# A change to a kernel

A Trainium2 kernel in Tile. Each change is traced through the code before it is run; then its result is given, and at the end why.

## The inputs

From the reference program:

~~~python
D_MODEL = 1024
BATCH = 1
SEQ = 256
DEPTH = 1
CHUNK = 64
EPS = 1e-6
RWKV_HEAD = 64
RWKV_HEADS = 8
RWKV_WIDTH = RWKV_HEADS * RWKV_HEAD
DECAY_LORA = 64
ICLR_LORA = 64
GATE_LORA = 128
GN_EPS = 64e-5
MLSTM_HEADS = 4
MLSTM_DK = 64
MLSTM_DV = 128
MLSTM_QK = MLSTM_HEADS * MLSTM_DK
MLSTM_WIDTH = MLSTM_HEADS * MLSTM_DV
CONV_WIDTH = 4
GATE_SOFTCAP = 15.0
MIX_WIDTH = RWKV_WIDTH + MLSTM_WIDTH
RWKV_COLS = 3 * RWKV_WIDTH + DECAY_LORA + ICLR_LORA + GATE_LORA
MLSTM_COLS = 2 * MLSTM_QK + 2 * MLSTM_WIDTH + 2 * MLSTM_HEADS
IN_COLS = RWKV_COLS + MLSTM_COLS
N_GROUPS = 4
EXPERTS_PER_GROUP = 8
N_EXPERTS = N_GROUPS * EXPERTS_PER_GROUP
TOP_K = 2
D_EXPERT = 256
DEPTH_2 = 2
N_EVEN = (DEPTH_2 + 1) // 2
N_ODD = DEPTH_2 // 2
GLA_HEADS = 4
GLA_DK = 64
GLA_DV = 128
GLA_RANK = 16
GLA_TAU = 16.0
GLA_CHUNK = 64
GLA_QK = GLA_HEADS * GLA_DK
GLA_V = GLA_HEADS * GLA_DV
SWA_HEADS = 8
SWA_KV_HEADS = 2
SWA_HEAD_DIM = 64
SWA_GROUP = SWA_HEADS // SWA_KV_HEADS
WINDOW = 128
def setup_inputs(seed=0):
    out = dict(first_inputs(seed))
    for name, value in second_inputs(seed + 1).items():
        if name != "x":
            out[name + "_2"] = value
    return out
def setup_inputs(seed=0):
    import zlib
    import numpy as np
    out = dict(_drawn_inputs(seed))
    spreads = {}
    factors = {'ada_b': 4.535,
     'mix_norm_w': 8.0,
     'rwkv_w_up': 25.304,
     'rwkv_k_k': 200.0,
     'rwkv_k_a': 4.478,
     'rwkv_gn_w': 64.0,
     'rwkv_gn_b': 200.0,
     'mlstm_conv_b': 200.0,
     'mlstm_i_b': 64.0,
     'mlstm_hn_w': 64.0,
     'ffn_norm_w': 34.528,
     'moe_b_group': 64.0,
     'moe_b_router': 64.0,
     'final_norm_w': 2.718,
     'gla_b_gate_2': 8.0,
     'gla_norm_w_2': 23.933,
     'attn_sinks_2': 200.0,
     'rwkv_w0': 8.0,
     'mlstm_conv_w': 8.0,
     'mlstm_f_b': 8.0,
     'ada_b_2': 2.956,
     'rel_bias_2': 20.594,
     'pool_scale_2': 5.947}
    for name, (base, spread) in spreads.items():
        noise = np.random.default_rng([zlib.crc32(name.encode()), seed]).standard_normal(out[name].shape)
        drawn = base * np.exp(spread * noise) if base else spread * noise
        out[name] = __import__('jax').numpy.asarray(drawn.astype(out[name].dtype))
    for name, factor in factors.items():
        out[name] = (out[name] * factor).astype(out[name].dtype)
    return out
~~~

## The kernel

This version passes the check below. Parts that the changes do not touch are left out, as marked.

~~~python
from contextlib import ExitStack
import numpy as np
import concourse.bass as bass
import concourse.tile as tile
from concourse import mybir
from concourse._compat import with_exitstack
F32 = mybir.dt.float32
F32R = mybir.dt.float32r
BF16 = mybir.dt.bfloat16
U32 = mybir.dt.uint32
I32 = mybir.dt.int32
AF = mybir.ActivationFunctionType
# ... lines 13 to 16 left out
D = 1024
EPS = 1e-6
GN_EPS = 64e-5
DECAY = float(np.exp(-0.5))
NEG = -1e30
LEVELS = (16, 32)
NWSLOT = 8
NSPLIT = 3
# ... lines 25 to 37 stand in the diff
for _n, _r in VEC_ROWS:
    VEC_OFF[_n] = _o
    _o += _r
assert _o <= 128
def shape_constants():
    parts = []
    off = {}
    def put(name, a):
# ... lines 46 to 49 left out
        parts.append(full)
# ... lines 51 to 53 left out
    same = (i[:, None] // 64 == i[None, :] // 64).astype(np.float32)
    put("hsel", (i[:, None] // 64 == np.arange(2)[None, :]).astype(np.float32))
    put("late", np.zeros((128, 0)))
# ... lines 57 to 92 left out
NEARLY, NCONST = COFF["late"][0], COFF["pool"][0]
class Net:
    def __init__(self, ctx, tc, I, const, out, dbg=None):
        self.tc, self.nc, self.I, self.out = tc, tc.nc, I, out
        self.dbg = dbg or {}
        self.cpool = ctx.enter_context(tc.tile_pool(name="const", bufs=1))
        self.wpool = ctx.enter_context(tc.tile_pool(name="wslots", bufs=NWSLOT))
        self.spool = ctx.enter_context(tc.tile_pool(name="wsplit", bufs=NSPLIT))
        self.tpool = ctx.enter_context(tc.tile_pool(name="work", bufs=NT4))
        self.mpool = ctx.enter_context(tc.tile_pool(name="misc", bufs=2))
        self.psum = ctx.enter_context(tc.tile_pool(name="psum", bufs=1, space=PSUM))
        self.dpool = ctx.enter_context(tc.tile_pool(name="scratch", bufs=1, space=bass.MemoryType.DRAM))
# ... lines 105 to 108 left out
        self.urgent, self.even = ("mg", "r"), False
    def mm(self, out, lhsT, rhs, **kw):
        n = 1
        for d in out.shape[1:]:
            n *= d
        self.now += max(n * (4 if rhs.dtype == F32 else 1) / 2400.0, 0.055) * self.mm_scale
        self.nc.tensor.matmul(out, lhsT, rhs, **kw)
    def later(self, name, gen, lane=0):
        self.lanes[lane].append((name, gen))
    def step(self, lane):
        name, gen = self.lanes[lane][0]
        if next(gen, None) is None:
            self.done.add(name)
            self.lanes[lane].pop(0)
    def mark(self, s):
        if "marks" in self.dbg:
            self.dbg["marks"].append((round(self.now, 1), round(self.loaded, 1), s))
# ... lines 126 to 147 left out
        return self.tc.high_priority(offset=n)
    def dump(self, name, t, idx=None):
        if name in self.dbg:
            d = self.dbg[name]
            self.nc.gpsimd.dma_start(d if idx is None else d[idx], t)
# ... lines 153 to 155 left out
    def ps(self, name, tag="mm"):
        return self.psum.tile([128, 512], F32, name=name, tag=tag, bufs={"mm": 7, "ada": 1}[tag])
    def t4(self, name, dt=F32):
        return self.tpool.tile([128, 1024], dt, name=name, tag="t4")
    def t1(self, name, n=256, dt=F32, bufs=2):
        return self.mpool.tile([128, n], dt, name=name, tag=f"t{n}", bufs=bufs)
# ... lines 162 to 174 left out
        h = self.spool.tile([128, 1024], F32R, name="wh", tag="wh")
# ... lines 176 to 187 left out
        nc, I = self.nc, self.I
# ... lines 189 to 220 left out
        nc, I = self.nc, self.I
# ... lines 222 to 247 left out
    def setup_vectors(self):
# ... lines 249 to 252 left out
        self.vcol = cp.tile([128, 128], F32, name="vcol")
        nc.vector.tensor_copy(self.vcol, p[:, :128])
        self.ident_r = cp.tile([128, 128], F32R, name="ident_r")
        nc.vector.tensor_copy(self.ident_r, self.c("ident"))
        self.omu = cp.tile([128, 14], F32, name="omu")
        o = VEC_OFF["rwkv_mu"]
        nc.vector.tensor_scalar(self.omu, self.vcol[:, o:o + 14], -1.0, 1.0, op0=ALU.mult, op1=ALU.add)
        o = VEC_OFF["rwkv_k_a"]
        self.oka = cp.tile([128, 4], F32, name="oka")
        nc.vector.tensor_scalar(self.oka, self.vcol[:, o:o + 4], -1.0, 1.0, op0=ALU.mult, op1=ALU.add)
    def rsqrt(self, out, v):
        self.nc.gpsimd.tensor_tensor(out, v, self.mhalf.to_broadcast(list(v.shape)), op=ALU.pow)
    def head_rsqrt(self, sq, prep, between=None):
        nc = self.nc
        p = self.ps("phs")
        for hp in range(4):
            for a in range(2):
                o = a * 8 + 2 * hp
                self.mm(p[:, o:o + 2], sq[:, hp * T + a * 128:hp * T + a * 128 + 128], self.c("hsel"),
                                 start=True, stop=True)
        v = self.mpool.tile([128, 16], F32, name="hv", tag="hv")
        prep(v, p[:, :16])
        r = self.mpool.tile([128, 16], F32, name="hr", tag="hr")
        self.rsqrt(r, v)
# ... lines 277 to 279 left out
    def tok_bcast(self, r, width):
# ... lines 281 to 283 left out
        nc.vector.tensor_copy(rb.rearrange("p (u w) -> p u w", w=width), r[:, :, None].to_broadcast([128, n, width]))
# ... lines 285 to 298 left out
    def ada_steps(self, which, srcs, rows, name, out):
        nc = self.nc
        acc = self.ps("pada", "ada")
        for k in range(8):
            w = self.ada_load(srcs, k)
            for j in range(4):
                nc.tensor.matmul(acc[32 * j:32 * j + 32, :], self.csil[:, which, k:k + 1].to_broadcast([128, 32]),
# ... lines 306 to 310 left out
        self.ada_cols(acc, rows, name, out)
        yield 2.9
    def ada_cols(self, p, rows, name, out):
# ... lines 314 to 317 left out
        m = out["m"] = self.cpool.tile([128, 16], F32, name=name)
# ... lines 319 to 336 left out
    def ada_vector(self, which, srcs, rows, name, out):
        nc = self.nc
        acc = None
        for k in range(8):
            w = self.ada_load(srcs, k)
            acc = w if acc is None else acc
            self.used(False)
            ck = self.csil[:, which, k:k + 1]
            for h in range(2):
                s = slice(h * 1024, (h + 1) * 1024)
                if k == 0:
                    nc.vector.tensor_scalar(acc[:, s], w[:, s], ck, None, op0=ALU.mult)
                else:
                    nc.vector.scalar_tensor_tensor(acc[:, s], w[:, s], ck, acc[:, s], op0=ALU.mult, op1=ALU.add)
            yield 2.9
        p = self.ps("pada", "ada")
# ... lines 353 to 368 stand in the diff
        self.nc.vector.scalar_tensor_tensor(sc, m[:, 8:16], 1.0, self.vcol[:, o:o + 8], op0=ALU.add, op1=ALU.mult)
        return sc
    def ss(self):
        return self.mpool.tile([128, 2, 2], F32, name="ss", tag="ss")
    def squares(self, ss, a, c, x):
        junk = self.t4("junk")
        self.nc.scalar.activation(junk[:, :x.shape[1]], x, AF.Square, accum_out=ss[:, c, a:a + 1])
        if c == 0:
            self.first_half(ss[:, 0, a:a + 1])
    def first_half(self, v):
        self.nc.vector.tensor_scalar(v, v, 1.0 / D, EPS, op0=ALU.mult, op1=ALU.add)
    def rstd(self, ss, a):
        v = self.mpool.tile([128, 1], F32, name="msq", tag="msq")
        self.nc.vector.scalar_tensor_tensor(v, ss[:, 1, a:a + 1], 1.0 / D, ss[:, 0, a:a + 1], op0=ALU.mult, op1=ALU.add)
        r = self.mpool.tile([128, 1], F32, name="rstd", tag="rstd", bufs=4)
        self.rsqrt(r, v)
        return r
    def normed(self, ss):
        xn = [self.t4("xn") for _ in range(2)]
        for a in range(2):
            self.nc.vector.tensor_scalar(xn[a], self.x[:, a], self.rstd(ss, a), None, op0=ALU.mult)
        return xn
    def turn(self, xn):
        banks = [self.ps("ptr") for _ in range(4)]
        for a in range(2):
            for k in range(8):
                self.nc.tensor.transpose(banks[k // 2][:, (k % 2) * T + a * 128:(k % 2) * T + a * 128 + 128],
                                         xn[a][:, k * 128:(k + 1) * 128], self.c("ident"))
        return banks
    def modulate(self, banks, scale, shift, parts=True):
        nc = self.nc
        H = []
        late = None
        def low(hT, hh, hl, sl):
            nc.vector.tensor_sub(hl[:, sl], hT[:, sl], hh[:, sl])
        for b, p in enumerate(banks):
            if b % 2 == 0:
                hT = self.t4("hT")
                hh, hl = (self.t4("hh", F32R), self.t4("hl", F32R)) if parts else (None, None)
                H.append((hT, hh, hl))
            o = (b % 2) * 512
            k = 2 * b
            nc.vector.tensor_scalar(hT[:, o:o + T], p[:, 0:T], scale[:, k:k + 1], shift[:, k:k + 1],
                                    op0=ALU.mult, op1=ALU.add)
            nc.scalar.activation(hT[:, o + T:o + 512], p[:, T:512], AF.Identity, scale=scale[:, k + 1:k + 2],
                                 bias=shift[:, k + 1:k + 2])
            if parts:
                sl = slice(o, o + 512)
                nc.scalar.copy(hh[:, sl], hT[:, sl])
                if late:
                    low(*late)
                late = (hT, hh, hl, sl)
        if late:
            low(*late)
        return H
    def norm_T(self, ss, scale, shift):
        with self.hi():
            return self.modulate(self.turn(self.normed(ss)), scale, shift)
    def cols(self, W, c0, n, perm=None, kcs=range(8)):
        self.jobs.append(self.col_pieces(W, c0, n, perm, kcs))
# ... lines 429 to 441 left out
    def ahead(self, n=1):
        while len(self.pieces) < n and self.jobs:
            p = next(self.jobs[0], None)
            if p is None:
                self.jobs.pop(0)
            else:
                self.pieces.append(p)
# ... lines 449 to 454 left out
        for _ in range(n // 128):
# ... lines 456 to 483 left out
    def all(gen):
        for _ in gen:
            pass
# ... lines 487 to 504 left out
    def rwkv_prep(self, H, S):
# ... lines 506 to 516 left out
        for _ in range(4):
            next(kg)
        self.fill(0)
        def up(w, rhs, evac, name):
# ... lines 521 to 541 left out
        ku, sq = self.t4("ku"), self.t4("sq")
# ... lines 543 to 547 left out
        nc.scalar.activation(eLx, csx, AF.Exp, scale=-DECAY)
        nc.scalar.activation(eN, cs, AF.Exp, scale=DECAY)
        nc.scalar.activation(eL, cs, AF.Exp, scale=-DECAY)
# ... lines 551 to 580 left out
        def gate():
# ... lines 582 to 598 left out
    def rwkv_core(self, S):
# ... lines 600 to 632 left out
        def chores():
# ... lines 634 to 722 left out
        for li, lev in enumerate(LEVELS):
# ... lines 724 to 730 left out
            for cp in range(2):
                half = slice(cp * 512, (cp + 1) * 512)
# ... lines 733 to 739 left out
        for _ in chore:
# ... lines 741 to 811 left out
            p = self.ps("py")
# ... lines 813 to 851 left out
    def split_act(self, t):
        h, l = self.t4("yh", F32R), self.t4("yl", F32R)
        for b in range(2):
            s = slice(b * 512, (b + 1) * 512)
            self.nc.scalar.copy(h[:, s], t[:, s])
            self.nc.vector.tensor_sub(l[:, s], t[:, s], h[:, s])
        return (t, h, l)
    def rwkv_out(self, S, Y):
        nc = self.nc
        yc, sq = self.t4("yc"), self.t4("ysq")
# ... lines 862 to 892 left out
    def mlstm_qk(self, H, S):
        nc = self.nc
        qk = S["qk"] = self.t4("qk")
        def conv(b, p):
            for i in range(2):
# ... lines 898 to 900 left out
                nc.scalar.activation(qk[:, s], u, AF.Identity, scale=self.vec("mlstm_conv_w", 12 + ch),
                                     bias=self.vec("mlstm_conv_b", ch))
# ... lines 903 to 917 left out
    def mlstm_core(self, S):
# ... lines 919 to 926 left out
        nc.scalar.activation(th, gt, AF.Tanh, scale=1.0 / 15.0)
# ... lines 928 to 932 left out
        nc.scalar.activation(e, ab, AF.Exp, scale=-1.0)
# ... lines 934 to 950 left out
        at = m("ga", 4)
# ... lines 952 to 969 left out
        nc.scalar.activation(em, mt, AF.Exp, scale=-1.0)
        yield 0.2
        pden = self.ps("pden")
        nt, sq = self.t4("nt"), self.t4("nsq")
        for hp in range(2):
            num = self.ps("pnum")
            pb = self.ps("pgb")
            for i in range(2):
                self.mm(pb[:, i * T:(i + 1) * T], self.c("ident")[0:4, 2 * hp + i:2 * hp + i + 1].to_broadcast([4, 128]),
                                 ngr, start=True, stop=True)
            sc = {}
            for i in range(2):
# ... lines 982 to 984 left out
                ps_ = sc[i] = self.ps("psc")
# ... lines 986 to 988 left out
            for i in range(2):
# ... lines 990 to 992 left out
                nc.vector.scalar_tensor_tensor(de[:, 0:T], pb[:, i * T:(i + 1) * T], at[:, 0, h:h + 1],
                                               self.c("negmask"), op0=ALU.add, op1=ALU.min)
                nc.vector.scalar_tensor_tensor(de[:, T:T + 128], pb[:, i * T + 128:(i + 1) * T], at[:, 1, h:h + 1],
                                               self.c("negmask")[:, 0:128], op0=ALU.add, op1=ALU.min)
                nc.scalar.activation(de, de, AF.Exp)
                nc.vector.tensor_mul(pm, de, sc[i][:, 0:384])
# ... lines 999 to 1012 left out
            nc.scalar.copy(nt[:, s], num)
            nc.scalar.activation(sq[:, s], nt[:, s], AF.Square)
        p = self.ps("pms")
        for h in range(4):
            for a in range(2):
                o = a * 4 + h
                self.mm(p[:, o:o + 1], sq[:, h * T + a * 128:h * T + a * 128 + 128], self.ones[:, 0:1],
                                 start=True, stop=True)
        yield 1.0
        qd = self.mpool.tile([128, 8], F32, name="qd", tag="qd", bufs=1)
# ... lines 1023 to 1025 left out
        q2 = self.mpool.tile([128, 8], F32, name="q2", tag="q2", bufs=1)
        nc.vector.scalar_tensor_tensor(q2, qd, EPS, qd, op0=ALU.mult, op1=ALU.mult)
        vv = self.mpool.tile([128, 8], F32, name="vv", tag="vv", bufs=1)
        nc.vector.scalar_tensor_tensor(vv, p[:, 0:8], 1.0 / 128, q2, op0=ALU.mult, op1=ALU.add)
        r = self.mpool.tile([128, 8], F32, name="rr", tag="rr", bufs=1)
        self.rsqrt(r, vv)
# ... lines 1032 to 1042 left out
        S["parts"] = self.split_act(out)
    def add_gated(self, banks, c, ss=None):
        nc = self.nc
        cols = slice(c * 512, (c + 1) * 512)
        t = self.t4("res")
        for a in range(2):
            nc.vector.tensor_mul(t[:, a * 512:(a + 1) * 512], banks[a], self.gate[:, cols])
        for a in range(2):
            nc.vector.tensor_add(self.x[:, a, cols], self.x[:, a, cols], t[:, a * 512:(a + 1) * 512])
            if ss is not None:
                self.squares(ss, a, c, self.x[:, a, cols])
    def out_proj_half(self, W, H, half, banks, start, ss=None):
        for c in range(2):
            self.cols(W, c * 512, 512, kcs=range(4 * half, 4 * half + 4))
        for c in range(2):
            if start:
                banks[c] = [self.ps("po") for _ in range(2)]
# ... lines 1060 to 1069 stand in the diff
        self.wgr = cp.tile([128, 8, 36], F32, name="wgr")
        small(self.wgr[:, :, 0:4], I["moe_w_group"][0].rearrange("(p j) n -> p j n", j=8))
        small(self.wgr[:, :, 4:36], I["moe_w_router"][0].rearrange("(p j) n -> p j n", j=8))
        self.bgr = cp.tile([128, 36], F32, name="bgr")
        small(self.bgr[:, 0:4], I["moe_b_group"].to_broadcast([128, 4]))
        small(self.bgr[:, 4:36], I["moe_b_router"].to_broadcast([128, 32]))
        self.fnw = cp.tile([128, 8], F32, name="fnw")
        small(self.fnw, I["ffn_norm_w"].rearrange("o (p j) -> p (o j)", j=8))
    def route(self, ss, scale, shift):
        nc = self.nc
        S = dict(scale=scale, shift=shift)
        cp = self.mpool
        small = lambda n, *shape, dt=F32: cp.tile([128, *shape], dt, name=n, tag=n, bufs=1)
# ... lines 1083 to 1085 left out
        for a in range(2):
            nc.vector.tensor_scalar(xp[a].rearrange("t (j p) -> t j p", j=8),
                                    self.x[:, a].rearrange("t (p j) -> t j p", j=8), self.rstd(ss, a), None, op0=ALU.mult)
        banks = self.turn(xp)
        hT = S["hT"] = [h[0] for h in self.modulate(banks, scale, shift, parts=False)]
        xh = S["xh"] = [self.t4("xph", F32R) for _ in range(2)]
        xl = S["xl"] = [self.t4("xpl", F32R) for _ in range(2)]
        for a in range(2):
            nc.scalar.copy(xh[a], xp[a])
            nc.gpsimd.tensor_tensor(xl[a], xp[a], xh[a], op=ALU.subtract)
# ... lines 1096 to 1101 left out
        nc.vector.tensor_add(lg, p[:, :72].rearrange("p (a n) -> p a n", a=2),
                             self.bgr[:, None, :].to_broadcast([128, 2, 36]))
# ... lines 1104 to 1115 left out
        for a in range(2):
            nc.scalar.activation(ex[:, a], lg[:, a, 0:4], AF.Exp, bias=ngm[:, a], accum_out=gs[:, a])
        io = self.c("iota32")
        oh = small("goh", 2, 4)
        nc.vector.tensor_tensor(oh, io[:, None, 0:4].to_broadcast([128, 2, 4]), gi.to_broadcast([128, 2, 4]),
                                op=ALU.is_equal)
        me = small("me", 2, 4, 8)
        nc.vector.tensor_mul(me, lg[:, :, 4:36].rearrange("p a (g e) -> p a g e", g=4),
                             oh[:, :, :, None].to_broadcast([128, 2, 4, 8]))
        sel = small("sel", 2, 8)
        nc.vector.tensor_reduce(sel, me.rearrange("p a g e -> p a e g"), axis=AX.X, op=ALU.add)
# ... lines 1127 to 1133 left out
        nc.gpsimd.tensor_tensor(d, m2[:, :, 1:2], m2[:, :, 0:1], op=ALU.subtract)
        w8 = small("w8", 2, 2, 8)
        nc.vector.tensor_tensor(w8, io[:, None, None, 0:8].to_broadcast([128, 2, 2, 8]),
                                ei[:, :, :, None].to_broadcast([128, 2, 2, 8]), op=ALU.is_equal)
# ... lines 1138 to 1140 left out
        ohb = oh[:, :, :, None].to_broadcast([128, 2, 4, 8])
        nc.vector.tensor_mul(B.rearrange("p a (g e) -> p a g e", g=4), b8[:, :, None, :].to_broadcast([128, 2, 4, 8]), ohb)
# ... lines 1143 to 1149 left out
        nc.vector.scalar_tensor_tensor(wt[:, :, 0:1], e1, 1.0, gs, op0=ALU.add, op1=ALU.mult)
        pos = S["pos"] = small("pos", 2, 32)
        nc.vector.scalar_tensor_tensor(pos, p[:, :64].rearrange("p (a e) -> p a e", a=2), 1.0, B,
                                       op0=ALU.add, op1=ALU.mult)
        nc.vector.tensor_scalar(pos, pos, -1.0, None, op0=ALU.add)
        OH = S["OH"] = [self.t4("OH", F32R) for _ in range(2)]
        def one_hot(e0, n):
            for a in range(2):
                nc.vector.tensor_tensor(OH[a][:, e0 * 32:(e0 + n) * 32].rearrange("p (e s) -> p e s", s=32),
                                        self.c("slots")[:, None, :].to_broadcast([128, n, 32]),
                                        pos[:, a, e0:e0 + n, None].to_broadcast([128, n, 32]), op=ALU.is_equal)
# ... lines 1161 to 1165 left out
        nc.vector.tensor_mul(w8, w8, wt[:, :, :, None].to_broadcast([128, 2, 2, 8]))
        nc.vector.tensor_add(b8, w8[:, :, 0], w8[:, :, 1])
        cw = S["cw"] = small("cw", 2, 32)
        nc.vector.tensor_mul(cw.rearrange("p a (g e) -> p a g e", g=4), b8[:, :, None, :].to_broadcast([128, 2, 4, 8]), ohb)
# ... lines 1170 to 1172 left out
    def gather(self, S, g):
        xg = [self.t4("xg") for _ in range(2)]
        cols = slice(g * 128, g * 128 + 256)
        for jp in range(4):
# ... lines 1177 to 1185 left out
            for i in range(2):
                j = 2 * jp + i
                o = xg[j // 4][:, (j % 4) * 256:(j % 4 + 1) * 256]
                sc, sh = S["scale"][:, j:j + 1], S["shift"][:, j:j + 1]
# ... lines 1190 to 1194 left out
    def slot_weights(self, S):
# ... lines 1196 to 1222 left out
        fi = S["flag"] = self.mpool.tile([1, 1], I32, name="ofl", tag="ofl", bufs=1)
        nc.vector.tensor_scalar(fi, m1, CAP - 0.5, None, op0=ALU.is_gt)
        yield
    def overflow(self, S, gate):
        nc, tc, I = self.nc, self.tc, self.I
        mp = self.mpool
        pos, cw = S["pos"], S["cw"]
        fl = nc.values_load(S["flag"][0:1, 0:1], engines=mybir.ALL_ENGINES, min_val=0, max_val=1)
        with tc.If(fl != 0):
            co = mp.tile([128, 2, 32], F32, name="cwo", tag="cwo", bufs=1)
# ... lines 1233 to 1238 left out
            pg, pT, py = (self.ps(n) for n in ("pog", "poT", "poy"))
            t = self.t4("ovt")
            with tc.For_i(0, 32, 1) as e:
# ... lines 1242 to 1252 left out
                cc = mp.tile([128, 1, 2], F32, name="ccol", tag="occ", bufs=1)
                nc.gpsimd.dma_start(cc, cd[bass.ds(e, 1)].rearrange("o p a -> p o a"))
                for a in range(2):
# ... lines 1256 to 1261 left out
                    sg, act, aT = t[:, 0:256], t[:, 256:512], t[:, 512:768]
# ... lines 1263 to 1268 left out
                    nc.scalar.copy(aT, pT[:, 0:256])
                    for c in range(2):
                        for k in range(2):
                            self.mm(py, aT[:, k * 128:(k + 1) * 128],
# ... lines 1273 to 1275 left out
                        nc.vector.tensor_add(yo[a][:, s], yo[a][:, s], py)
            for a in range(2):
                nc.vector.tensor_mul(yo[a], yo[a], gate)
                nc.vector.tensor_add(self.x[:, a], self.x[:, a], yo[a])
    def moe_order(self):
        for g in range(9):
            for ep in range(2):
                if g < 8:
                    for e in (4 * g + 2 * ep, 4 * g + 2 * ep + 1):
                        yield "gate", e
                        yield "up", e
                if g > 0 and ep == 0:
                    for e in range(4 * g - 4, 4 * g):
                        yield "down", e
    def moe_loads(self):
        nc, I = self.nc, self.I
        self.moe_w, self.moe_free = {}, NWSLOT
        for n, (kind, e) in enumerate(self.moe_order()):
            spare = 0 <= n - NWSLOT < MOE_AHEAD
# ... lines 1295 to 1297 left out
            src = W.rearrange("(k p) n -> p k n", p=128) if kind == "down" else \
                W.rearrange("(h p j) n -> p h (j n)", h=1, j=8)
            if spare:
# ... lines 1301 to 1304 left out
                for h in range(2):
                    v = src[:, h] if kind == "down" else src[:, 0, h * 1024:(h + 1) * 1024]
                    nc.sync.dma_start(w[h], v)
            else:
                w = self.slot()
                self.moe_free -= 1
                if kind == "down":
# ... lines 1312 to 1316 left out
            yield
    def moe_use(self, kind, e, half):
        w, spare = self.moe_w[kind, e]
        return w[half]
    def moe_done(self, *keys):
        for k in keys:
            self.moe_free += not self.moe_w.pop(k)[1]
# ... lines 1324 to 1343 stand in the diff
            nc.vector.tensor_mul(t, sg, p[:, 0:256])
            nc.vector.tensor_mul(t, t, p[:, 256:512])
            return t
        def down(g, t):
            pT = self.ps("paT")
            for k in range(2):
# ... lines 1350 to 1367 stand in the diff
                for a in range(2):
# ... lines 1369 to 1396 stand in the diff
    def attn_consts(self):
        nc, I = self.nc, self.I
        cp = self.cpool
        self.sink = cp.tile([128, 8], F32, name="sink")
        nc.gpsimd.dma_start(self.sink, I["attn_sinks_2"].to_broadcast([128, 8]))
        self.wglr = cp.tile([128, 8, 16], F32, name="wglr")
        nc.gpsimd.dma_start(self.wglr, I["attn_w_in_2"][0].rearrange("(k p) n -> p k n", p=128)[:, :, 1536:1552])
        self.wgg = cp.tile([16, 256], F32, name="wgg")
        nc.gpsimd.dma_start(self.wgg, I["gla_w_gate_2"][0])
        self.gmask = cp.tile([128, 64], I32, name="gmask")
        nc.vector.tensor_copy(self.gmask, self.c("gla_mask"))
        rb = cp.tile([32, 8], F32, name="relb")
        nc.gpsimd.dma_start(rb, I["rel_bias_2"])
        yield
        p = self.ps("prb")
        self.mm(p[:, 0:8], self.c("buckets")[0:32, :], rb, start=True, stop=True)
        bv = cp.tile([128, 8], F32, name="bvec")
        nc.vector.tensor_copy(bv, p[:, 0:8])
        rows = self.t4("brow")
        nc.gpsimd.memset(rows[0:8, 0:384], NEG)
        p = self.ps("prr")
        self.mm(p[0:8, 0:128], bv, self.c("ident_rev"), start=True, stop=True)
        nc.vector.tensor_copy(rows[0:8, 128:256], p[0:8, 0:128])
        brow = self.dpool.tile([8, 384], F32, name="brow_d")
        nc.gpsimd.dma_start(brow, rows[0:8, 0:384])
        yield
        self.bias_d = self.dpool.tile([2, 128, 1024], F32, name="bias_d")
        for i in range(2):
            f = self.t4("bflip")
            src = bass.AP(tensor=brow.tensor, offset=brow.offset + 4 * i * 384, ap=[[1, 128], [384, 4], [1, 256]])
            nc.gpsimd.dma_start(f.rearrange("p (h k) -> p h k", h=4), src)
            yield
            t = self.t4("bias")
            for j in range(2):
                p = self.ps("pbf")
                self.mm(p, self.c("ident_rev"), f[:, j * 512:(j + 1) * 512], start=True, stop=True)
                nc.scalar.copy(t[:, j * 512:(j + 1) * 512], p)
            nc.gpsimd.dma_start(self.bias_d[i], t)
    def load_bias(self):
        t = [self.t4("bias") for _ in range(2)]
        for i in range(2):
            self.nc.gpsimd.dma_start(t[i], self.bias_d[i])
        return t
    def attn_in(self, H, S):
        nc, I = self.nc, self.I
# ... lines 1442 to 1462 left out
        for i in range(2):
            s = slice(i * T, (i + 1) * T)
            nc.vector.tensor_scalar(z[:, s], p[:, s], self.vec("gla_b_gate_2", i), None, op0=ALU.add)
        nc.scalar.activation(ab, z, AF.Abs)
        nc.scalar.activation(ab, ab, AF.Exp, scale=-1.0)
        nc.scalar.activation(ab, ab, AF.Ln, bias=1.0)
        nc.vector.scalar_tensor_tensor(lf, z, 0.0, ab, op0=ALU.min, op1=ALU.subtract)
        for i in range(2):
            s = slice(i * T, (i + 1) * T)
            nc.vector.tensor_tensor_scan(cs[:, s], self.c("reset64"), lf[:, s], 0.0, op0=ALU.mult, op1=ALU.add)
        te = self.t4("ge")
        eb, enb = te[:, 0:512], te[:, 512:1024]
        nc.scalar.activation(eb, cs, AF.Exp, scale=1.0 / 16)
        nc.scalar.activation(enb, cs, AF.Exp, scale=-1.0 / 16)
        c3 = lambda t: t.rearrange("p (u s) -> p u s", s=64)
        ed = z
        nc.vector.tensor_sub(c3(ed), c3(cs)[:, :, 63:64].to_broadcast([128, 8, 64]), c3(cs))
        nc.scalar.activation(ed, ed, AF.Exp, scale=1.0 / 16)
# ... lines 1481 to 1486 left out
        for _ in range(2):
# ... lines 1488 to 1502 left out
        sq = S["sq"] = self.t4("sq")
# ... lines 1504 to 1516 left out
        def gate():
# ... lines 1518 to 1526 left out
    def gla(self, S):
# ... lines 1528 to 1531 left out
        at = self.t4("gat")
# ... lines 1533 to 1596 left out
        sq = self.t4("gsq")
# ... lines 1598 to 1615 left out
    def swa(self, S, bias):
        nc = self.nc
        sq, skv = S["sq"], S["skv"]
# ... lines 1619 to 1638 left out
        def softmax(i, g, t, m):
            h = i + 4 * g
            s, pr = t[:, 0:384], t[:, 384:768]
            nc.scalar.activation(pr[:, 0:T], s[:, 0:T], AF.Exp, bias=m[:, 0:1], accum_out=m[:, 2:3])
            nc.scalar.activation(pr[:, T:384], s[:, T:384], AF.Exp, bias=m[:, 1:2], accum_out=m[:, 3:4])
            nc.scalar.activation(m[:, 4:6], m[:, 0:2], AF.Exp, bias=self.sink[:, h:h + 1])
# ... lines 1645 to 1648 left out
        def turned(t):
# ... lines 1650 to 1654 left out
            nc.scalar.copy(pt, p[:, 0:384])
        def values(i, g, t):
# ... lines 1657 to 1661 left out
            v1 = skv[:, T + 128 + g * 64:T + 128 + g * 64 + 64]
            self.mm(o, v, pt[:, 0:T], start=True, stop=False, skip_group_check=True)
            self.mm(o[:, 128:T], v1, pt[:, T:384], start=False, stop=True, skip_group_check=True)
            if i % 2 == 1:
                c = i // 2 + 2 * g
                nc.scalar.copy(out[:, c * T:(c + 1) * T], po[i // 2, g][:, 0:T])
        order = [(i, g) for i2 in range(2) for g in range(2) for i in (2 * i2, 2 * i2 + 1)]
        live = {}
# ... lines 1670 to 1680 left out
    def row_pieces(self, W, r0):
        nc = self.nc
        for half in range(2):
            w = self.slot()
            r = r0 + half * 256
            nc.sync.dma_start(w.rearrange("p (k n) -> p k n", k=2), W[r:r + 256, :].rearrange("(k p) n -> p k n", p=128))
            for k in range(2):
                h, l = self.split(w[:, k * 1024:(k + 1) * 1024])
                yield [(half * 2 + k, h, l)]
    def mlp_announce(self, w1, w2):
        for g in range(9):
            if g < 8:
                self.cols(w1, g * 512, 512)
            if g > 0:
                self.jobs.append(self.row_pieces(w2, (g - 1) * 512))
    def mlp(self, H, ss, last):
# ... lines 1697 to 1699 left out
        for g in range(9):
            if g == 8:
                r = last()
            if g < 8:
                sq = self.t4("fsq")
                fh, fl = self.t4("fh", F32R), self.t4("fl", F32R)
                def evac(b, p, sq=sq, fh=fh, fl=fl):
                    s = slice(b * 512, (b + 1) * 512)
                    nc.scalar.activation(sq[:, s], p, AF.Relu)
                    nc.vector.tensor_mul(sq[:, s], sq[:, s], p)
                    nc.scalar.copy(fh[:, s], sq[:, s])
                    nc.vector.tensor_sub(fl[:, s], sq[:, s], fh[:, s])
                self.all(self.chan_steps(512, H, evac))
# ... lines 1713 to 1716 left out
            if pend is not None:
                gp, ph, pl = pend
                def half(kc, h, l, c):
# ... lines 1720 to 1727 left out
                for _ in range(2 if gp == 7 else 4):
                    (kc, h, l), = self.piece()
                    for c in range(2):
                        half(kc, h, l, c)
            pend = cur
        ends = [self.piece()[0] for _ in range(2)]
        for c in range(2):
            for kc, h, l in ends:
                half(kc, h, l, c)
            self.add_gated([banks[0, c], banks[1, c]], c, ss)
        return r
    def pool_load(self):
        I = self.I
        n = CONST.shape[1] - NCONST
        self.band = self.t4("band")[:, 0:n]
        self.nc.sync.dma_start(self.band, self.const_ap[:, NCONST:])
# ... lines 1744 to 1751 stand in the diff
        WS = [self.split(w[:, s * 1024:(s + 1) * 1024]) for s in range(2)]
        banks = {}
        hh, hl = [self.t4("hh", F32R) for _ in range(2)], [self.t4("hl", F32R) for _ in range(2)]
        cst = lambda n: self.band[:, COFF[n][0] - NCONST:COFF[n][0] - NCONST + COFF[n][1]]
        def pooled(gi):
            win = (2, 4, 8, 16)[gi]
            band, head = cst(f"band{win}"), cst(f"head{win}")
            p = self.ps("pwin")
            for i in range(2):
                c = slice((2 * gi + i) * 128, (2 * gi + i + 1) * 128)
                o = p[:, i * T:(i + 1) * T]
                self.mm(o[:, 128:T], xn[1][:, c], band[:, 0:128], start=(i == 0), stop=False, skip_group_check=True)
                self.mm(o[:, 0:16], xn[0][:, c], head, start=False, stop=True, skip_group_check=True)
                self.mm(o[:, 16:BAND], xn[0][:, c], band[:, 16:], start=False, stop=True, skip_group_check=True)
            for i in range(2):
                k = 2 * gi + i
                s = slice((k % 4) * T, (k % 4 + 1) * T)
                nc.scalar.activation(hh[k // 4][:, s], p[:, i * T:(i + 1) * T], AF.Copy, scale=scale[:, k:k + 1])
                nc.vector.scalar_tensor_tensor(hl[k // 4][:, s], p[:, i * T:(i + 1) * T], scale[:, k:k + 1],
                                               hh[k // 4][:, s], op0=ALU.mult, op1=ALU.subtract)
        def product(gi):
# ... lines 1773 to 1784 left out
            if gi % 2:
                self.add_gated(banks[c], c, ss)
# ... lines 1787 to 1796 left out
    def ada2(self, l, s, name, out):
        W = self.I["ada_w_2"][l, s]
        r = 12 + 6 * (2 * l + s)
        def steps():
            yield from (self.ada_vector if l else self.ada_steps)(1, [W[:, 0:2048]], [r, r + 2], name, out)
            out["sc"] = self.combine(out["m"], "norm_w_2", (2 * l + s) * 8, name + "s")
# ... lines 1803 to 1807 left out
    def run(self):
        nc, I = self.nc, self.I
        A = {n: {} for n in ("m", "g1", "f", "00", "g20", "01", "10", "g21", "11")}
        self.setup()
        gen = self.ada_steps(0, [I["ada_w"][0][:, 0:2048]], [0, 2], "ada_m", A["m"])
        self.setup_rest()
        next(gen), next(gen)
        ss = self.ss()
# ... lines 1816 to 1818 left out
        xt = self.turn(self.normed(ss))
        self.all(gen)
# ... lines 1821 to 1826 left out
        m = A["m"]["m"]
        sc = self.cpool.tile([128, 8], F32, name="sc_m")
        nc.vector.scalar_tensor_tensor(sc, m[:, 8:16], 1.0, p[:, 0:8], op0=ALU.add, op1=ALU.mult)
        H = self.modulate(xt, sc, m)
        self.setup_vectors()
        S, M = {}, {}
        self.later("mg", self.mlstm_gates(H, M))
# ... lines 1834 to 1838 left out
        self.ada1(2, 5, "g1", A["g1"])
        self.ada1(3, 4, "f", A["f"], tokens=False)
        self.ada2(0, 0, "ada00", A["00"])
        self.ada2_gates(0, "gates20", A["g20"])
        self.ada2(0, 1, "ada01", A["01"])
# ... lines 1844 to 1847 left out
        self.mark("core")
        S["gate"]()
        yr = self.rwkv_out(S, Y)
        self.dump("yr", yr)
        self.mark("out")
        HH, banks = [self.split_act(yr), None], {}
        self.need("mg", "mqk", "mv", "mo")
# ... lines 1855 to 1863 stand in the diff
        self.expert_loads = self.moe_loads()
        for _ in range(NWSLOT - 4):
            next(self.expert_loads)
        self.all(self.out_proj_half(I["w_out"][0], HH, 1, banks, False, ss))
        for _ in range(4 + MOE_AHEAD):
            next(self.expert_loads)
        self.dump("x1", self.x)
        self.need("f")
        mf = A["f"]["m"]
        scf = self.cpool.tile([128, 8], F32, name="sc_f")
# ... lines 1874 to 1914 stand in the diff
        HH = [None, self.split_act(osw)]
        banks = {}
        self.later("po", self.out_proj_half(I["attn_w_out_2"][0], HH, 1, banks, True))
        og = self.gla(S)
        self.dump("og", og)
        self.need("po")
        HH[0] = self.split_act(og)
        ss = self.ss()
        self.all(self.out_proj_half(I["attn_w_out_2"][0], HH, 0, banks, False, ss))
        self.dump("x4", self.x)
        self.mlp_announce(I["mlp_w1_2"][0], I["mlp_w2_2"][0])
        self.ahead(1)
        self.need("ada01")
        self.gate = self.ada_gate(A["g20"]["m"], 1, "g01")
        H = self.norm_T(ss, A["01"]["sc"], A["01"]["m"])
        ss = self.ss()
        self.ada2(1, 0, "ada10", A["10"])
        self.ada2_gates(1, "gates21", A["g21"])
        self.ada2(1, 1, "ada11", A["11"])
# ... lines 1934 to 1942 stand in the diff
        xn = self.normed(ss)
        ss = self.ss()
        self.pool_mixer(xn, A["10"]["sc"], ss)
        self.dump("x6", self.x)
        self.mlp_announce(I["mlp_w1_2"][1], I["mlp_w2_2"][1])
        self.ahead(1)
# ... lines 1949 to 1955 stand in the diff
        self.final_norm(ss, fw, lambda a: ot[a])
        for a in range(2):
            nc.sync.dma_start(self.out[0, a * 128:(a + 1) * 128, :], ot[a])
@with_exitstack
def tile_net(ctx, tc, ins, const, out, dbg=None):
    net = Net(ctx, tc, ins, const, out, dbg)
    if True:
        net.run()
_INS = ['x', 'c', 'ada_w', 'ada_b', 'mix_norm_w', 'w_in', 'rwkv_mu', 'rwkv_w0', 'rwkv_w_up', 'rwkv_a0', 'rwkv_a_up',
        'rwkv_g_up', 'rwkv_k_k', 'rwkv_k_a', 'rwkv_r_k', 'rwkv_gn_w', 'rwkv_gn_b', 'mlstm_conv_w', 'mlstm_conv_b',
        'mlstm_i_b', 'mlstm_f_b', 'mlstm_hn_w', 'w_out', 'ffn_norm_w', 'moe_w_group', 'moe_b_group', 'moe_w_router',
        'moe_b_router', 'moe_w_gate', 'moe_w_up', 'moe_w_down', 'final_norm_w', 'c_2', 'norm_w_2', 'ada_w_2',
        'ada_b_2', 'attn_w_in_2', 'gla_w_gate_2', 'gla_b_gate_2', 'gla_norm_w_2', 'attn_sinks_2', 'attn_w_out_2',
        'rel_bias_2', 'pool_w_2', 'pool_scale_2', 'mlp_w1_2', 'mlp_w2_2', 'final_norm_w_2']
_OUTS = [((1, 256, 1024), 'float32')]
def kernel(**inputs):
# ... lines 1972 to 1980 left out
    const = nc.dram_tensor("in_const_dram", CONST.shape, F32, kind="ExternalInput").ap()
# ... lines 1982 to 1986 left out
~~~

## The check

Each version is built for the chip and then run in the instruction-level simulator with its race detector on. The run must end, and the outputs must be finite and agree with the reference within bounds. A version can fail by a data race, a semaphore race, a deadlock, NaN or inf, wrong values, a read of memory that it has not written, or a refusal by the build. The simulator fills memory that was never written with NaN and refuses most reads of bytes that still belong to an earlier tile. Tile gives a tile its slot at its first write; tiles of one tag take their slots in the order in which the code first writes them, while other ready work may be reordered; a deadlock over slots is found when the kernel is built.

## Change 1, to the kernel above

~~~diff
--- before.py
+++ after.py
@@ -25,13 +25,14 @@
 LOAD = 2.91
 NT4 = 22
 CAP = 32
-MOE_AHEAD = 5
+MOE_AHEAD = 7
 BAND = 143
 VEC_ROWS = [
     ("rwkv_mu", 14), ("rwkv_w0", 4), ("rwkv_a0", 4), ("rwkv_k_k", 4),
     ("rwkv_k_a", 4), ("rwkv_r_k", 4), ("rwkv_gn_w", 4), ("rwkv_gn_b", 4), ("mlstm_conv_w", 16),
     ("mlstm_conv_b", 4), ("mlstm_hn_w", 4),
     ("norm_w_2", 32), ("gla_b_gate_2", 2), ("gla_norm_w_2", 1), ("pool_scale_2", 8),
+    ("final_norm_w", 8), ("final_norm_w_2", 8),
 ]
 VEC_OFF = {}
 _o = 0
@@ -353,16 +354,20 @@
         for j in range(4):
             self.mm(p[32 * j:32 * j + 32, :], self.ones[:, 0:32], acc[:, j * 512:(j + 1) * 512], start=True, stop=True)
         self.ada_cols(p, rows, name, out)
-    def ada_gate(self, m, half, name):
+    def rows_of(self, m, name):
         g = self.t4(name)
         for i in range(2):
             p = self.ps("pgate")
             for j in range(4):
-                o = 8 * half + 4 * i + j
+                o = 4 * i + j
                 self.mm(p[:, j * 128:(j + 1) * 128], m[:, o:o + 1].to_broadcast([128, 128]), self.c("ident"),
                         start=True, stop=True)
             self.nc.scalar.copy(g[:, i * 512:(i + 1) * 512], p)
         return g
+    def ada_gate(self, m, half, name):
+        return self.rows_of(m[:, 8 * half:8 * half + 8], name)
+    def vecs(self, name, n=8):
+        return self.vcol[:, VEC_OFF[name]:VEC_OFF[name] + n]
     def combine(self, m, wname, w0, name):
         sc = self.cpool.tile([128, 8], F32, name=name)
         o = VEC_OFF[wname] + w0
@@ -1060,10 +1065,6 @@
             yield from self.tok_steps(4, self.lhs_of(H), banks[c], start, not start)
             if not start:
                 self.add_gated(banks[c], c, ss)
-    def bcast_row(self, ap, name):
-        t = self.t4(name)
-        self.nc.gpsimd.dma_start(t, ap.to_broadcast([128, D]))
-        return t
     def moe_consts(self, small):
         nc, I = self.nc, self.I
         cp = self.cpool
@@ -1324,20 +1325,20 @@
         while self.moe_free > 0:
             if next(self.expert_loads, self) is self:
                 break
-    def moe(self, S, ss):
+    def moe(self, S):
         nc = self.nc
         acc = {(a, c): self.ps("pacc") for a in range(2) for c in range(2)}
-        chores = self.attn_consts()
         weights = self.slot_weights(S)
-        def gate_up(g, ep, p):
+        def gate_up(g, eps, p):
+            es = [e for ep in eps for e in (2 * ep, 2 * ep + 1)]
             for j in range(8):
                 for m in range(2):
-                    for e in (2 * ep, 2 * ep + 1):
+                    for e in es:
                         lo = (j % 4) * 256 + (g % 2) * 128 + 32 * e
                         self.mm(p[32 * e:32 * e + 32, m * 256:(m + 1) * 256], S["xg"][j // 4][:, lo:lo + 32],
                                 self.moe_use(("gate", "up")[m], 4 * g + e, j // 4)[:, (j % 4) * 256:(j % 4 + 1) * 256],
                                 start=(j == 0 and m == 0), stop=(j == 7), skip_group_check=True)
-            self.moe_done(*((k, 4 * g + 2 * ep + i) for i in range(2) for k in ("gate", "up")))
+            self.moe_done(*((k, 4 * g + e) for e in es for k in ("gate", "up")))
         def act(p):
             sg, t = self.t1("sgm"), self.t1("actm")
             nc.scalar.activation(sg, p[:, 0:256], AF.Sigmoid)
@@ -1350,18 +1351,18 @@
                 nc.tensor.transpose(pT[:, k * 128:(k + 1) * 128], t[:, k * 128:(k + 1) * 128], self.c("ident"))
             aT = self.t1("aT")
             nc.scalar.copy(aT, pT[:, 0:256])
-            yh, yl = self.t4("mh", F32R), self.t4("ml", F32R)
+            yh, yl, yg = self.t4("mh", F32R), self.t4("ml", F32R), self.t4("mg")
             cwg = S["cws"][:, g:g + 1]
+            py = [self.ps("pyd") for _ in range(2)]
+            for e, k, c in ((e, k, c) for e in range(4) for k in range(2) for c in range(2)):
+                self.mm(py[c][32 * e:32 * e + 32, :], aT[:, k * 128 + 32 * e:k * 128 + 32 * e + 32],
+                        self.moe_use("down", 4 * g + e, k)[:, c * 512:(c + 1) * 512],
+                        start=(k == 0), stop=(k == 1))
             for c in range(2):
-                py = self.ps("pyd")
-                for k in range(2):
-                    for e in range(4):
-                        self.mm(py[32 * e:32 * e + 32, :], aT[:, k * 128 + 32 * e:k * 128 + 32 * e + 32],
-                                self.moe_use("down", 4 * g + e, k)[:, c * 512:(c + 1) * 512],
-                                start=(k == 0), stop=(k == 1))
                 s = slice(c * 512, (c + 1) * 512)
-                nc.scalar.activation(yh[:, s], py, AF.Copy, scale=cwg)
-                nc.vector.scalar_tensor_tensor(yl[:, s], py, cwg, yh[:, s], op0=ALU.mult, op1=ALU.subtract)
+                nc.vector.scalar_tensor_tensor(yg[:, s], py[c], cwg, gate[:, s], op0=ALU.mult, op1=ALU.mult)
+                nc.scalar.copy(yh[:, s], yg[:, s])
+                nc.vector.tensor_sub(yl[:, s], yg[:, s], yh[:, s])
             self.moe_done(*(("down", 4 * g + e) for e in range(4)))
             for c in range(2):
                 s = slice(c * 512, (c + 1) * 512)
@@ -1369,28 +1370,34 @@
                     o = S["OT"][g // 4][:, (g % 4) * T + a * 128:(g % 4) * T + a * 128 + 128]
                     self.mm(acc[a, c], o, yh[:, s], start=(g == 0), stop=False)
                     self.mm(acc[a, c], o, yl[:, s], start=False, stop=(g == 7))
-                if g == 7:
-                    self.add_gated([acc[a, c] for a in range(2)], c, ss)
+        def residual():
+            for a in range(2):
+                _, h, l = self.split_act(self.x[:, a])
+                for c in range(2):
+                    s = slice(c * 512, (c + 1) * 512)
+                    self.mm(acc[a, c], self.ident_r, h[:, s], start=False, stop=False)
+                    self.mm(acc[a, c], self.ident_r, l[:, s], start=False, stop=False)
         prev = None
         for g in range(8):
             if g == 2:
-                self.gate = self.ada_gate(S["gate"], 1, "g_f")
-                self.overflow(S, self.gate)
+                self.overflow(S, gate)
             p = self.ps("pgu")
-            gate_up(g, 0, p)
             if g == 0:
+                gate_up(0, (0, 1), p)
                 next(weights)
-            if g > 0:
+                gate = self.ada_gate(S["gate"], 1, "g_f")
+                prev = act(p)
+                next(weights)
+            else:
+                gate_up(g, (0,), p)
                 down(g - 1, prev)
-            gate_up(g, 1, p)
-            prev = act(p)
-            if g == 0:
-                next(weights)
+                gate_up(g, (1,), p)
+                prev = act(p)
             if g % 2 == 1 and g < 7:
                 S["xg"] = self.gather(S, g + 1)
-            next(chores, None)
-            self.hook(g)
+        residual()
         down(7, prev)
+        return acc
     def final_norm(self, ss, w_row, out):
         for a in range(2):
             self.nc.vector.scalar_tensor_tensor(out(a), self.x[:, a], self.rstd(ss, a), w_row, op0=ALU.mult, op1=ALU.mult)
@@ -1744,8 +1751,6 @@
         w = self.pool_w = self.slot()
         self.nc.sync.dma_start(w.rearrange("p (g k n) -> p g k n", g=4, k=2),
                                I["pool_w_2"][0].rearrange("g (k p) n -> p g k n", p=128))
-        self.pool_scale = self.t4("psr")
-        self.nc.sync.dma_start(self.pool_scale, I["pool_scale_2"].to_broadcast([128, D]))
     def pool_mixer(self, xn, scale, ss):
         nc = self.nc
         w = self.pool_w
@@ -1855,9 +1860,11 @@
         core, po = self.mlstm_core(M), self.out_proj_half(I["w_out"][0], HH, 0, banks, True)
         self.need("g1")
         self.gate = self.ada_gate(A["g1"]["m"], 0, "g_m")
+        consts = self.attn_consts()
         for _ in core:
             next(po, None)
         self.all(po)
+        self.all(consts)
         self.dump("ym", M["out"])
         HH[1] = M["parts"]
         ss = self.ss()
@@ -1874,41 +1881,46 @@
         nc.vector.scalar_tensor_tensor(scf, mf[:, 8:16], 1.0, self.fnw, op0=ALU.add, op1=ALU.mult)
         R = self.route(ss, scf, mf)
         R["gate"] = A["g1"]["m"]
-        ss = self.ss()
-        late = {}
-        def hook(g):
-            if g == 4:
-                late["fw"] = self.bcast_row(I["final_norm_w"].rearrange("(o d) -> o d", o=1), "fw")
-            if g == 6:
-                late["bias"] = self.load_bias()
-        self.hook = hook
-        self.moe(R, ss)
-        self.dump("x2", self.x)
-        y = [self.t4("y") for _ in range(2)]
+        acc = self.moe(R)
+        fw = self.rows_of(self.vecs("final_norm_w"), "fw")
+        fw2 = self.t4("fw2")
+        nc.scalar.activation(fw2, fw, AF.Square)
+        sx, sy = self.ss(), self.ss()
+        sq = [self.t4("junk") for _ in range(2)]
+        for c in range(2):
+            s = slice(c * 512, (c + 1) * 512)
+            for a in range(2):
+                nc.scalar.activation(sq[a][:, s], acc[a, c], AF.Square, accum_out=sx[:, c, a:a + 1])
+                nc.vector.scalar_tensor_tensor(sq[a][:, s], sq[a][:, s], 1.0, fw2[:, s], op0=ALU.mult, op1=ALU.mult,
+                                               accum_out=sy[:, c, a:a + 1])
+            if c == 0:
+                self.first_half(sx[:, 0])
+        v = self.mpool.tile([128, 8, 2], F32, name="vn", tag="vn", bufs=1)
+        v1, r1, v2, r2, q, ri = (v[:, i] for i in range(6))
+        nc.vector.scalar_tensor_tensor(v1, sx[:, 1], 1.0 / D, sx[:, 0], op0=ALU.mult, op1=ALU.add)
+        self.rsqrt(r1, v1)
+        nc.vector.tensor_add(v2, sy[:, 0], sy[:, 1])
+        nc.vector.tensor_mul(v2, v2, r1)
+        nc.vector.tensor_mul(v2, v2, r1)
+        self.first_half(v2)
+        self.rsqrt(r2, v2)
+        nc.vector.tensor_mul(q, r1, r2)
         xn = [self.t4("xn") for _ in range(2)]
-        sy = self.mpool.tile([128, 2], F32, name="sy", tag="sy", bufs=1)
-        r1s = []
-        for a in range(2):
-            nc.vector.tensor_mul(y[a], self.x[:, a], late["fw"])
-            junk = self.t4("junk")
-            nc.scalar.activation(junk, y[a], AF.Square, accum_out=sy[:, a:a + 1])
-            r1 = self.rstd(ss, a)
-            r1s.append(r1)
-            q = self.mpool.tile([128, 4], F32, name="q12", tag="q12", bufs=2)
-            nc.vector.tensor_mul(q[:, 0:1], r1, r1)
-            nc.vector.tensor_mul(q[:, 1:2], q[:, 0:1], sy[:, a:a + 1])
-            self.first_half(q[:, 1:2])
-            self.rsqrt(q[:, 2:3], q[:, 1:2])
-            nc.vector.tensor_mul(q[:, 3:4], r1, q[:, 2:3])
-            nc.vector.tensor_scalar(xn[a], y[a], q[:, 3:4], None, op0=ALU.mult)
+        for a in range(2):
+            nc.vector.tensor_scalar(xn[a][:, 0:512], acc[a, 0], q[:, a:a + 1], None, op0=ALU.mult)
+            nc.scalar.activation(xn[a][:, 512:1024], acc[a, 1], AF.Copy, scale=q[:, a:a + 1])
         self.need("ada00")
-        H = self.modulate(self.turn(xn), A["00"]["sc"], A["00"]["m"])
-        for a in range(2):
-            nc.scalar.activation(self.x[:, a], y[a], AF.Copy, scale=r1s[a])
+        sc = self.cpool.tile([128, 8], F32, name="sc_00")
+        nc.vector.tensor_mul(sc, A["00"]["sc"], self.vecs("final_norm_w"))
+        H = self.modulate(self.turn(xn), sc, A["00"]["m"])
+        nc.vector.tensor_mul(ri, v2, r2)
+        for a in range(2):
+            nc.vector.scalar_tensor_tensor(self.x[:, a], xn[a], ri[:, a:a + 1], fw, op0=ALU.mult, op1=ALU.mult)
         self.dump("x3", self.x)
+        bias = self.load_bias()
         S = {}
         self.attn_in(H, S)
-        osw = self.swa(S, late["bias"])
+        osw = self.swa(S, bias)
         self.dump("os", osw)
         self.need("gqk", "gv", "gates20")
         self.gate = self.ada_gate(A["g20"]["m"], 0, "g00")
@@ -1934,9 +1946,9 @@
         def last():
             self.need("ada10", "gates21")
             self.pool_load()
-            g = self.ada_gate(A["g21"]["m"], 0, "g10")
-            self.nc.gpsimd.tensor_tensor(g, g, self.pool_scale, op=ALU.mult)
-            return g
+            m = self.cpool.tile([128, 8], F32, name="pool_gate")
+            nc.vector.tensor_mul(m, A["g21"]["m"][:, 0:8], self.vecs("pool_scale_2"))
+            return self.rows_of(m, "g10")
         gate = self.mlp(H, ss, last)
         self.dump("x5", self.x)
         self.gate = gate
@@ -1949,7 +1961,7 @@
         self.need("ada11")
         self.gate = self.ada_gate(A["g21"]["m"], 1, "g11")
         H = self.norm_T(ss, A["11"]["sc"], A["11"]["m"])
-        fw = self.bcast_row(I["final_norm_w_2"].rearrange("(o d) -> o d", o=1), "fw2")
+        fw = self.rows_of(self.vecs("final_norm_w_2"), "fw")
         ss = self.ss()
         self.mlp(H, ss, lambda: None)
         ot = [self.t4("ot") for _ in range(2)]
~~~

### Trace

1. Hunks in order.
- `MOE_AHEAD` 5→7: more spare expert weights; loop `range(4 + MOE_AHEAD)`.
- `VEC_ROWS` gains two 8-row entries in `vcol`.
- `rows_of`, `ada_gate`, `vecs`: a t4 tile and two "pgate" banks (tag mm).
- `bcast_row` removed.
- `moe` loses `ss`, `chores`; `gate_up` takes a list `eps`.
- `down`: two "pyd" banks live, new t4 `yg`, gate applied before the scatter.
- `residual()` adds x into `acc`; g=0 reordered; `acc` returned.
- `pool_scale` DMA removed.
- `attn_consts` run after `self.all(po)`.
- Post-MoE norm reads `acc` from PSUM; new tiles fw, fw2, sq, vn, sc_00; bias loaded later.
- `last()` builds `pool_gate`.
- Final `fw` from `rows_of`.

2. Does `vcol` hold the rows? Old sum: 14+7×4=42, +16+4+4=66, +32+2+1+8=109. New sum 125, within `assert _o <= 128`. `final_norm_w` takes rows 109..116, `final_norm_w_2` 117..124. The lines that load these rows (setup) are left out; the diff touches no loader. `pool_scale_2` already sat at 101..108. `rows_of` makes g[:, o*128+n] = m[n, o], the chunk-per-column layout that `combine` feeds to `modulate`; consistent.

3. `rows_of`: lhsT `m[:, o:o+1]` broadcast to [128,128], rhs ident, fp32, four start/stop matmuls into disjoint columns; a start clears bits, not data, and nothing accumulates. For half=1, slice 8:16 with o=0..7 gives the old columns 8..15. Sound.

4. Do PSUM slots suffice in `moe`? Tag mm has 7. `acc` slots come at first write, in `down(0)` at g=1.
- g=0: pgu0 live; `slot_weights` banks (left out), two pgate: 3 plus those. `act` frees pgu0.
- g=1: pgu1, paT (freed by the aT copy), py0, py1, then acc (0,0),(1,0),(0,1),(1,1): 1+2+4=7; py tiles free after the `yg` ops, which need no bank.
- g=3 `down(2)`: acc 4 + pgu + py0 + py1 = 7. paT is released by `nc.scalar.copy(aT, pT…)`, which precedes the py matmuls by data dependence. It fits exactly.
- `down(7)`: pgu7 is already released by `act`; 6.
- After: acc 4 + pgate 2 = 6. `turn` wants four "ptr" banks with three free; the fourth needs an acc release, and the last readers of acc are the `xn` writes, which precede `turn` and need no PSUM slot. No cycle.
- g=2: `overflow` declares three banks beside acc 4, as before: 7.

5. Does g=0 starve weight slots? `moe_order`: n=0..7 are gate/up of experts 0..3, all `self.slot()`, 8 = NWSLOT. Spare is n=8..14. The run preloads 4, then 4+7=11, so n=0..14. `gate_up(0,(0,1))` needs exactly n=0..7. g=1 ep0 needs n=8..11, down 0..3 is n=12..15; n=15 loads after `moe_done` frees 8 at g=0. g=1 ep1 is n=16..19. Loads are issued ahead of use through the `moe_free > 0` loop. Closed.

6. t4 pressure, NT4=22. The spare allocation lines are left out; if they use t4 (`for h in range(2)` DMA into `w[h]`), seven spares take 14 tiles against 10. At that point `route` holds xp 2, hT 2, xh 2, xl 2, OH 2, xg 2; OT 2 and gate 1 follow in `moe`. Is that 14+12 > 22? Lifetimes: xp dies after xh/xl; hT lives to `overflow` at g=2; xh, xl, OH live through the last gather. Route's peak: xp, hT, xh, xl = 8 → 22 with 14 spares; xp frees, OH 2 → 22; then gather(0) needs xg 2 → 24, while spares are first freed at g=1, after `gate_up` reads xg. Under the old value the same count is 10+8+2=20, then OT 2 at g=0 → 22; at g=1 four spares free 8 before yh/yl. That fits the old kernel exactly, which supports a two-tile reading, but hT's last use in `overflow` and the spare tile source are left out. Under that reading the new count passes 22 before g=1.

7. Test of step 6: what did the change free at that time? `chores` tiles started after g=0; the old `self.gate` g_m dies at `add_gated` before route. The new code adds `g_f` at g=0, earlier than before. Nothing is freed before g=1. With one t4 per spare half, 24 > 22 at gather(0), and release of any spare needs xg written: a slot cycle. If spares come from elsewhere (lines 1301–1304 unseen, e.g. halves in `spool` or freed const space), no cycle follows; `spool` has 3 slots per tag, too few for all 14 halves, and wslots are all 8 taken, so t4, shape [128,1024] equal to each half, is the likely pool. The uncertain part is hT: if `overflow` uses other data, hT dies after the router matmul; `S["hT"]` is stored in S, which points to later use. Without hT: 14+xh/xl 4+OH 2+xg 2=22, then OT and g_f at g=0 give 25, still over, unless OT is not t4.

8. PSUM accumulation. `gate_up(0,(0,1))`: start at j=0,m=0 for each e in its own quadrant; m=1 columns overwrite on clear bits. In `down`, order e,k,c: each bank and quadrant gets k=0 start then k=1. `residual` has start=False onto acc started at g=0, stop in `down(7)`. Correct sums.

9. Is `residual` reading the right x? `overflow` at g=2 adds into `self.x` earlier; x + Σ gate·w·y equals the old result, since gate is per column. `gate` is bound at g=0, before `down(0)` and `overflow`.

10. Norm algebra. sx = Σx², sy = Σx²fw²; v2 = r1²·sy/D+EPS; xn = x·r1·r2, fw folded into `sc`; ri = v2·r2 = 1/r2, so x = acc·r1·fw. Matches. Each VectorE op has at most one PSUM input. ScalarE and VectorE read different banks in the xn step. `sx[:,0]` is written for both a before `first_half`. "ss" has 2 slots; route's ss is dead by then.

11. `attn_consts` writes `bias_d` long before `load_bias`; banks there: 4 po plus transient ones. `pool_gate` product equals the old g·pool_scale.

12. Weighing. Arithmetic, banks and PSUM slots close. The open fault is the t4 count: two more spares are held from before `route` until g=1, while xg, OT and the earlier g_f must be written first; the old count sits at 22 by the same tally. That rests partly on unseen allocation lines, and a deliberate raise to 7 may have been sized to fit. If the tally holds, the build finds a slot deadlock; otherwise it passes. Forecast: deadlock over t4 slots, ahead of a pass.

Verdict before the run: it deadlocks (chance of passing: 42 in 100).

### Result

The version passed the check.

## Why change 1 passed

A near version deadlocked:

~~~text
DeadlockException: Deadlock detected!
Tile pbf_2473 (needed by I-2474, InstMatmult from kernel.py::116) is waiting for a slot of tag 'mm' of pool 'psum' (bufs=7); all of that tag's slots are held by pgb_2451, po_2349, po_2350, po_2460, po_2461, psc_2454, psc_2457.
Tile wh_2655 (needed by I-2657, InstTensorCopy from kernel.py::179) is waiting for a slot of tag 'wh' (without tag= or offset=, a tile's tag is its name) of pool 'wsplit' (bufs=3); all of that tag's slots are held by wh_2606, wh_2610, wh_2628.
[cut]
~~~

From that version to this one:

~~~diff
--- before.py
+++ after.py
@@ -1864,6 +1864,6 @@
         for _ in core:
             next(po, None)
-            next(consts, None)
         self.all(po)
+        self.all(consts)
         self.dump("ym", M["out"])
         HH[1] = M["parts"]
~~~

The place that decides is the PSUM tag `mm` (bufs=7) where `attn_consts` now runs. `consts = self.attn_consts()` only creates a generator. `self.all(consts)` after `self.all(po)` traces its writes once `mlstm_core` is exhausted. Only the four "po" banks are then live, held until `add_gated` in the second `out_proj_half`. "prb", "prr" and each "pbf" are freed by a copy right after their matmul, so 4+1 = 5 slots suffice.

The near version ran `next(consts, None)` inside `for _ in core`. The message shows pbf_2473 (needed by I-2474) waiting while pgb_2451, psc_2454, psc_2457 and po_2349, po_2350, po_2460, po_2461 hold 1+2+4 = 7 slots. The po banks cannot be released before the core ends.

The message is cut before it says why pgb and psc stayed held. Likely the core's remaining tiles come after pbf, or after the "bias" tile that is copied from pbf, in their tag's write order. The wait of wh_2655 is likely a consequence.

The rule is the check's stated one: a tile gets its slot at its first write, and tiles of one tag are first written in code order. The count of 7 comes from `ps` and the message. The chip was not run.

The trace in hindsight. Steps 6, 7 and 12 went wrong. Step 6 assumed the spare weights are t4 pairs and that hT "lives to `overflow`"; no printed line shows either.

Step 7's fallback, "OT and g_f at g=0 give 25, still over", treated a peak as a cycle. The printed `moe` runs `gate_up(g, (0,), p)` before `down(g - 1, prev)`. At g=1 that call reads only the existing xg and spares n=8..11 and itself takes no new t4 tile. On the trace's own reading it frees 8 tiles, and in the printed lines OT and `gate` are first read in `down(0)`. Without hT the trace's count before OT and g_f is 14+4+2+2 = 22; it leaves out whatever the unprinted lines of `slot_weights` take. The peak of 25 and "Nothing is freed before g=1" did not by themselves prove a deadlock; with hT alive the 24 at gather(0) would be a cycle. The passing version has no t4 cycle.

Step 11 was right ("4 po plus transient ones"), and step 1 had named the ordering that keeps `mm` within 7 there: "`attn_consts` run after `self.all(po)`".

To carry over. When a generator that takes pool tiles is moved next to another, count the tag's live tiles at the point where it is advanced. Call a count above `bufs` a deadlock only if releasing the holders needs the waiting tile or one written after it.
